# A change to a kernel

A Trainium2 kernel in raw Bass. Each change is traced through the code before it is run; then its result is given, and at the end why.

## The inputs

From the reference program:

~~~python
D_MODEL = 1024
BATCH = 1
SEQ = 512
DEPTH = 1
EPS = 1e-6
D_FF = 2816
MLA_HEADS = 8
QK_NOPE = 64
QK_ROPE = 32
V_DIM = 64
Q_LORA = 384
KV_LORA = 256
ROPE_THETA = 10000.0
DIL_PATTERNS = ((128, 1), (512, 4), (2048, 16))
DIL_GROUPS = len(DIL_PATTERNS)
DIL_HEADS_PER_GROUP = 8
DIL_HEADS = DIL_GROUPS * DIL_HEADS_PER_GROUP
DIL_HEAD_DIM = 64
MAX_DIL = max(r for _, r in DIL_PATTERNS)
NUM_BUCKETS = 32
MAX_DISTANCE = 2048
BLK = 128
MLA_WIDTH = MLA_HEADS * V_DIM
DIL_WIDTH = DIL_HEADS_PER_GROUP * DIL_HEAD_DIM
IN_SIZES = (Q_LORA, KV_LORA, QK_ROPE,
            DIL_HEADS * DIL_HEAD_DIM, DIL_HEADS * DIL_HEAD_DIM, DIL_HEADS * DIL_HEAD_DIM,
            D_MODEL, D_MODEL)
D_IN = int(sum(IN_SIZES))
IN_OFFSETS = tuple(int(v) for v in np.cumsum(IN_SIZES)[:-1])
NEG_INF = -1e30
kernel_name = "hybrid_mla_dilated_gated_macaron"
_drawn_inputs = setup_inputs
def setup_inputs(seed: int = 0) -> dict:
    key = jax.random.key(seed)
    ks = jax.random.split(key, 24)
    def w(k, shape, fan_in):
        return jax.random.normal(k, shape, jnp.float32) * (fan_in ** -0.5)
    def gain(k, shape):
        return 1.0 + 0.02 * jax.random.normal(k, shape, jnp.float32)
    x = jax.random.normal(ks[0], (BATCH, SEQ, D_MODEL), jnp.float32)
    offset = jax.random.randint(ks[1], (BATCH, 1), 0, 4096, dtype=jnp.int32)
    positions = offset + jnp.arange(SEQ, dtype=jnp.int32)[None, :]
    L = DEPTH
    return {
        "x": x,
        "positions": positions,
        "rel_bias": 0.5 * jax.random.normal(ks[2], (NUM_BUCKETS, DIL_HEADS), jnp.float32),
        "norm_final": gain(ks[3], (D_MODEL,)),
        "ffn1_norm": gain(ks[4], (L, D_MODEL)),
        "ffn1_w_gate": w(ks[5], (L, D_MODEL, D_FF), D_MODEL),
        "ffn1_w_up": w(ks[6], (L, D_MODEL, D_FF), D_MODEL),
        "ffn1_w_down": w(ks[7], (L, D_FF, D_MODEL), D_FF),
        "mix_norm": gain(ks[8], (L, D_MODEL)),
        "w_in": w(ks[9], (L, D_MODEL, D_IN), D_MODEL),
        "b_gate": 0.01 * jax.random.normal(ks[10], (L, 2 * D_MODEL), jnp.float32),
        "q_norm": gain(ks[11], (L, Q_LORA)),
        "w_uq": w(ks[12], (L, Q_LORA, MLA_HEADS * (QK_NOPE + QK_ROPE)), Q_LORA),
        "kv_norm": gain(ks[13], (L, KV_LORA)),
        "w_ukv": w(ks[14], (L, KV_LORA, MLA_HEADS * (QK_NOPE + V_DIM)), KV_LORA),
        "w_br_mla": w(ks[15], (L, MLA_WIDTH, D_MODEL), MLA_WIDTH),
        "w_br_dil": w(ks[16], (L, DIL_WIDTH, D_MODEL), DIL_WIDTH),
        "w_out": w(ks[17], (L, D_MODEL, D_MODEL), D_MODEL),
        "ffn2_norm": gain(ks[18], (L, D_MODEL)),
        "ffn2_w_gate": w(ks[19], (L, D_MODEL, D_FF), D_MODEL),
        "ffn2_w_up": w(ks[20], (L, D_MODEL, D_FF), D_MODEL),
        "ffn2_w_down": w(ks[21], (L, D_FF, D_MODEL), D_FF),
    }
def setup_inputs(seed=0):
    import zlib
    import numpy as np
    out = dict(_drawn_inputs(seed))
    spreads = {}
    factors = {'norm_final': 8.997,
     'ffn1_norm': 6.653,
     'mix_norm': 8.0,
     'b_gate': 64.0,
     'q_norm': 8.0,
     'kv_norm': 8.0,
     'ffn2_norm': 20.25}
    for name, (base, spread) in spreads.items():
        noise = np.random.default_rng([zlib.crc32(name.encode()), seed]).standard_normal(out[name].shape)
        drawn = base * np.exp(spread * noise) if base else spread * noise
        out[name] = __import__('jax').numpy.asarray(drawn.astype(out[name].dtype))
    for name, factor in factors.items():
        out[name] = (out[name] * factor).astype(out[name].dtype)
    return out
~~~

## The kernel

This version passes the check below. Parts that the changes do not touch are left out, as marked.

~~~python
import math
from contextlib import ExitStack
import concourse.bass as bass
import numpy as np
from concourse import mybir
F32 = mybir.dt.float32
F32R = mybir.dt.float32r
I32 = mybir.dt.int32
ALU = mybir.AluOpType
ACT = mybir.ActivationFunctionType
AX = mybir.AxisListType
P = 128
SEQ = 512
BLOCKS = SEQ // P
# ... lines 15 to 24 left out
GROUPS, GROUP_HEADS, HEAD_DIM = 3, 8, 64
PAIRS = GROUP_HEADS // 2
DIL_QKV = GROUPS * GROUP_HEADS * HEAD_DIM
NUM_BUCKETS, MAX_DISTANCE = 32, 2048
STRIDES = (1, 4, 16)
NEG_INF = -1e30
MLA_SCALE = QK_DIM ** -0.5
DIL_SCALE = HEAD_DIM ** -0.5
def _few_bits(value, bits, parts):
    out = []
    for _ in range(parts - 1):
# ... lines 36 to 60 left out
        ("up1", 2 * KF, 2 * KF), ("down1", 3 * KM, KM), ("latent", 6, 6), ("mla", 2 * MLA_HEADS, 3 * MLA_HEADS),
        ("dil", 12 * PAIRS, 11 * PAIRS), ("merge", KM, 2 * KM), ("out", KM, KM),
        ("up2", 2 * KF, 2 * KF), ("down2", 3 * KM, KM),
    ):
        PIECES[name], CHUNKS[name] = n, c
        n, c = n + pieces, c + chunks
    PIECES["end"], CHUNKS["end"] = n, c
_lay_out_stream()
def first_chunk(h):
    return CHUNKS["mla"] + 3 * h
# ... lines 71 to 80 stand in the diff
G_FFN1, G_MIX, G_FFN2, G_FINAL, G_Q, G_KV = 0, KM, 2 * KM, 3 * KM, 4 * KM, 4 * KM + KQ
G_BIAS = G_KV + KKV
G_END = G_BIAS + 2 * KM
T5_LEN = (3 * P - 1, 2 * P - 1, 2 * P - 1)
T5_AT = (0, T5_LEN[0], T5_LEN[0] + T5_LEN[1])
T5_END = sum(T5_LEN)
COPIES = 16
DMA_SCRATCH = 8192
SMALL_AT, TILES_AT = (DMA_SCRATCH + 128) // 4, 16384 // 4
def t5_bucket(distance):
    exact = NUM_BUCKETS // 2
    d = np.maximum(distance, 1).astype(np.float32)
    scaled = np.log(d / np.float32(exact)) / np.float32(math.log(MAX_DISTANCE / exact))
    large = exact + (scaled * np.float32(NUM_BUCKETS - exact)).astype(np.int32)
    return np.where(distance < exact, distance, np.minimum(large, NUM_BUCKETS - 1))
# ... lines 96 to 108 stand in the diff
        c[row, C_FREQ] = freq.astype(np.float32)[row % 16]
        cosine = row < QK_DIM
        c[row, C_TURN] = 0.25 if cosine else 0.0
        c[row, C_PHASE] = math.pi / 2 if cosine else 0.0
        c[row, C_SIGN] = -1.0 if QK_DIM <= row < QK_DIM + 16 else 1.0
    c[:, C_EPS] = EPS
    onehot = np.zeros((NUM_BUCKETS, T5_END), np.float32)
    mask = np.full((GROUP_HEADS, T5_END), NEG_INF, np.float32)
    for g, stride in enumerate(STRIDES):
        apart = (T5_LEN[g] + 1) // 2 + (P // 2 if g == 0 else 0) - 1 - np.arange(T5_LEN[g])
        unit = 4 if g == 2 else 1
        ok = (apart >= 0) & (apart <= P) & (apart % unit == 0)
        bucket = t5_bucket(np.maximum(apart, 0) // unit * stride)
        at = T5_AT[g] + np.arange(T5_LEN[g])
        onehot[bucket[ok], at[ok]] = 1.0
        mask[:, at[ok]] = 0.0
    return c, onehot, mask
def decoder_layer(nc, x_t, positions, rel_bias, gains_in, tables, onehot_in, mask_in, ffn, w_latent, w_lora_up,
# ... lines 127 to 138 left out
    def sem(name):
        return ctx.enter_context(nc.semaphore(name))
    with ctx:
        const = sb("const", [P, C_END])
        gains = sb("gains", [P, G_END])
        half_bias = sb("half_bias", [P, 2 * KM])
        stats = sb("stats", [P, 2, GROUPS, 2, 2 * BLOCKS])
        weight = sb("weight", [P, GROUPS, 4 * BLOCKS])
# ... lines 147 to 151 left out
        small = sum(-(-n // 8) * 8 for n in (C_END, G_END, 2 * KM, 2 * GROUPS * 2 * 2 * BLOCKS, GROUPS * 4 * BLOCKS,
# ... lines 153 to 159 left out
        w_lo = sb("w_lo", [P, SPLIT, TILES * P], F32R)
        rstd = sb("rstd", [P, SEQ])
        sumsq = sb("sumsq", [P, SEQ])
        square = sb("square", [P, SEQ])
        work = sb("work", [P, 4, SEQ])
        rope = sb("rope", [P, SEQ])
        rstd_first, rstd_mix, rstd_square, rstd_keys, query_scale, latent_mean, rstd_final = (
            token_rstd[:, n * BLOCKS:(n + 1) * BLOCKS] for n in range(7))
        root_first, root_mix, root_keys, root_query, root_final = (token_root[:, n * BLOCKS:(n + 1) * BLOCKS] for n in range(5))
# ... lines 169 to 175 stand in the diff
        first_squares = shared("first_squares", [P, HALF, 2 * SEQ])
        pair_sum = shared("pair_sum", [P, 2 * SEQ])
        shared("hid_head", [P, KF + KF // 2 - 2 * HALF - 2, SEQ])
        position_i = shared("position_i", [P, SEQ], I32)
        turns = shared("turns", [P, SEQ])
        t5_onehot = shared("t5_onehot", [NUM_BUCKETS, T5_END])
        t5_mask = shared("t5_mask", [GROUP_HEADS, T5_END])
        t5_row = shared("t5_row", [GROUP_HEADS, T5_END])
        t5_rel = shared("t5_rel", [NUM_BUCKETS, GROUPS * GROUP_HEADS])
# ... lines 185 to 203 left out
        dil_q = shared("dil_q", [P, GROUPS, SEQ])
        dil_k = shared("dil_k", [P, GROUPS, SEQ])
        dil_vt = shared("dil_vt", [P, 2, SEQ])
        dil_v = shared("dil_v", [P, GROUPS, BLOCKS, P])
# ... lines 208 to 213 left out
        bank = [ctx.enter_context(nc.psum_tensor(f"bank{i}", [P, SEQ], F32)) for i in range(8)]
        raw_loaded = [sem(f"raw_loaded{i}") for i in range(RAW)]
        hi_ready, lo_ready = sem("hi_ready"), sem("lo_ready")
        piece_done = sem("piece_done")
        inner_done, chunk_taken = sem("inner_done"), sem("chunk_taken")
        x_loaded = [sem(f"x_loaded{k}") for k in range(KM)]
        gains_loaded, scalars_loaded = sem("gains_loaded"), sem("scalars_loaded")
        zeros_ready, position_loaded = sem("zeros_ready"), sem("position_loaded")
        const_loaded, table_loaded = sem("const_loaded"), sem("table_loaded")
        act_rounded, act_split = sem("act_rounded"), sem("act_split")
        squared, sumsq_added = sem("squared"), sem("sumsq_added")
        norm_full, root_ready, rstd_ready = sem("norm_full"), sem("root_ready"), sem("rstd_ready")
        rstd_spread, mean_ready = sem("rstd_spread"), sem("mean_ready")
        half_loaded, half_hi, half_lo = sem("half_loaded"), sem("half_hi"), sem("half_lo")
        pair_added = sem("pair_added")
        silu_ready, hid_rounded, hid_split = sem("silu_ready"), sem("hid_rounded"), sem("hid_split")
        angle_ready, rows_ready = sem("angle_ready"), sem("rows_ready")
        setup_act, setup_pe = sem("setup_act"), sem("setup_pe")
        skew_stored = sem("skew_stored")
        bias_loaded = [sem(f"bias_loaded{g}") for g in range(GROUPS)]
        own = sem("own")
        gate_ready = sem("gate_ready")
        head_ready, mask_ready = sem("head_ready"), sem("mask_ready")
        mla_scores, mla_max, mla_exp, mla_scaled = sem("mla_scores"), sem("mla_max"), sem("mla_exp"), sem("mla_scaled")
        turned, turned_taken, pv_done = sem("turned"), sem("turned_taken"), sem("pv_done")
        mixed_taken = sem("mixed_taken")
# ... lines 240 to 246 stand in the diff
        y_ready, stored = sem("y_ready"), sem("stored")
        def load(sp, s, d, source, tiles):
            if s >= RAW:
                sp.wait_ge(lo_ready, s + d - (RAW - 1))
            sp.dma_start(raw[:, s % RAW, 0:tiles * P], source).then_inc(raw_loaded[s % RAW], 16)
        def split_hi(act, s, d, tiles):
            act.wait_ge(raw_loaded[s % RAW], 16 * (s // RAW + 1) + 16 // RAW * d)
            if s >= SPLIT:
                act.wait_ge(piece_done, s + d - (SPLIT - 1))
# ... lines 256 to 343 left out
        def _(pool):
            pool.wait_ge(raw_loaded[2], 16)
            pool.dma_start(const[:, 0:C_FREQ], tables[:, 0:C_FREQ]).then_inc(const_loaded, 16)
            pool.dma_start(position_i[QK_NOPE:P, :], positions.to_broadcast([P - QK_NOPE, SEQ])).then_inc(position_loaded, 16)
# ... lines 348 to 351 left out
            row = t5_row[:, :].rearrange("h (a n) -> h a n", a=1).to_broadcast([GROUP_HEADS, COPIES, T5_END])
# ... lines 353 to 362 left out
            for k in range(POOL_CHUNKS):
                pool.wait_ge(gain_applied, k + 1)
                pool.wait_ge(rstd_copied, 1)
                nc.gpsimd.tensor_tensor(x[:, k, :], work[:, k, :], rstd[:, :], ALU.mult).then_inc(pool_y_ready, 1)
        @block.tensor
        def _(pe):
# ... lines 369 to 372 left out
            def token_sums(source, out, start=True, stop=True):
                for b in range(BLOCKS):
                    last = nc.tensor.matmul(out[:, b:b + 1], source[:, b * P:(b + 1) * P], ones[:, 0:1],
                                            start=start and b == 0, stop=stop, skip_group_check=True)
                return last
            def spread(n, source, out):
                pe.wait_ge(rstd_ready, n + 1)
                for b in range(BLOCKS):
                    last = nc.tensor.matmul(out[:, b * P:(b + 1) * P], source[:, b:b + 1].to_broadcast([P, P]), ident,
                                            start=True, stop=True, skip_group_check=True)
                last.then_inc(rstd_spread, 1)
            def up_turn(f, turn, i, first=False):
                for q in range(4):
# ... lines 386 to 415 left out
                    if first and f == 0 and q == 3:
                        pe.wait_ge(table_loaded, 48)
                        for g in range(GROUPS):
# ... lines 419 to 444 left out
            for _ in range(WARM_UP):
                nc.tensor.matmul(bank[7][:, :], work[:, 0, 0:P], work[:, 0, :], start=True, stop=True)
# ... lines 447 to 482 left out
            def score(h, i):
# ... lines 484 to 486 left out
                for b, (out, diagonal) in enumerate(((bank[2][:, 0:P], bank[2][:, 0:P]),
# ... lines 488 to 490 left out
                    nc.tensor.matmul(out, mla_q[0:QK_DIM, h % 2, b * P:(b + 1) * P],
                                     mla_k[0:QK_DIM, h % 2, 0:(b + 1) * P], start=True, stop=False, skip_group_check=True)
                    last = nc.tensor.matmul(diagonal, mask_ident[:, :], mask_causal[:, :], start=False, stop=True,
                                            skip_group_check=True)
                last.then_inc(mla_scores, 1)
            def turn_probs(h, i, part):
# ... lines 497 to 499 left out
                at = 0
                for key in ((0,), (1,), (2, 3))[part]:
                    for b in range(key, BLOCKS):
                        row = b * (b + 1) // 2 + key
                        last = nc.tensor.transpose(bank[5 + unit % 2][:, at:at + P], mla_p[:, row * P:(row + 1) * P], ident)
                        at += P
                last.then_inc(turned, 1)
            def attend(h, i):
                for key in range(BLOCKS):
                    part, at = ((0, 0), (1, 4 * P), (2, 7 * P), (2, 9 * P))[key]
                    pe.wait_ge(turned_taken, 4 * h + 2 + part + 8 * i)
                    width = SEQ - key * P
                    for e in range(2):
                        last = nc.tensor.matmul(bank[7][V_DIM * e:V_DIM * (e + 1), key * P:SEQ], mla_v[:, e, key, :],
                                                probs_t[:, e, at:at + width], start=key == 0, stop=key == BLOCKS - 1,
                                                skip_group_check=True)
# ... lines 516 to 545 left out
            def dil_score(g, i):
                if g:
                    pe.wait_ge(dil_taken, 2 * g + 6 * i)
                for b in range(BLOCKS):
                    for e in range(2):
                        rows = slice(HEAD_DIM * e, HEAD_DIM * (e + 1))
                        one, two = (bank[2], bank[3]) if e == 0 else (bank[4], bank[7])
                        if g == 0:
                            out = (one[:, 0:P], one[:, P:3 * P], two[:, 0:2 * P], two[:, 2 * P:SEQ])[b]
                            keys = slice(max(b - 1, 0) * P, (b + 1) * P)
                        else:
                            out, keys = one[:, b * P:(b + 1) * P], tokens(g, b)
                        last = nc.tensor.matmul(out, dil_q[rows, g, tokens(g, b)], dil_k[rows, g, keys],
                                                start=True, stop=True, skip_group_check=True)
# ... lines 560 to 567 left out
            def turn_dil(part, i):
                for e in range(2):
# ... lines 570 to 576 left out
                    for at, column in enumerate(columns):
                        last = nc.tensor.transpose(bank[5 + e][:, at * P:(at + 1) * P],
                                                   dil_p[:, e, column:column + P], ident)
                    last.then_inc(turned, 1)
            def attend_dil(part, i):
                pe.wait_ge(turned_taken, 4 * MLA_HEADS + 2 * part + 8 * i + 2)
                for n in range(2 if part < 2 else BLOCKS):
                    for e in range(2):
                        rows = slice(HEAD_DIM * e, HEAD_DIM * (e + 1))
                        if part < 2:
                            key = 2 * part + n
                            width = min(2 * P, SEQ - key * P)
                            last = nc.tensor.matmul(bank[2][rows, key * P:key * P + width], dil_v[:, 0, key, rows],
                                                    probs_t[:, e, 2 * n * P:2 * n * P + width], start=key == 0, stop=False,
                                                    skip_group_check=True)
                        else:
                            last = nc.tensor.matmul(bank[2][rows, n:SEQ:BLOCKS], dil_v[:, part - 1, n, rows],
                                                    probs_t[:, e, n * P:(n + 1) * P], start=False,
                                                    stop=part == 3 and n == BLOCKS - 1, skip_group_check=True)
                        if n == (1 if part < 2 else BLOCKS - 1):
                            last.then_inc(pv_done, 1)
            def dilated_pair(i, first=False):
# ... lines 599 to 622 left out
                dil_project(4)
                pe.wait_ge(chunk_taken, c + e + 4)
                dil_score(1, i)
                dil_project(5)
                dil_project(6)
                pe.wait_ge(chunk_taken, c + e + 6)
                dil_score(2, i)
                dil_project(7)
                pe.wait_ge(chunk_taken, c + e + 7)
                turn_dil_values(0, i)
# ... lines 633 to 647 stand in the diff
                turn_dil(0, i)
                pe.wait_ge(v_taken, 3 * i + 3)
                for half in range(2):
                    last_gate(half)
                    use(2 * half + 1)
            dilated_pair(0, first=True)
            with pe.Fori(1, PAIRS) as i:
                dilated_pair(i)
            with pe.Fori(0, KM // 4) as i:
# ... lines 657 to 681 left out
        def _(act):
            act.dma_start(gains[:, :], gains_in).then_inc(gains_loaded, 16)
            act.dma_start(const[:, C_FREQ:C_END], tables[:, C_FREQ:C_END]).then_inc(scalars_loaded, 16)
            act.wait_ge(zeros_ready, 1)
            nc.scalar.activation(mla_stats[:, 0, 0:1], work[:, 0, 0:1], ACT.Sqrt)
# ... lines 687 to 696 left out
            def root(n, sums, features, out):
                act.wait_ge(scalars_loaded, 16)
                act.wait_ge(norm_full, n + 1)
                nc.scalar.activation(out, sums, ACT.Sqrt, bias=const[:, C_EPS:C_EPS + 1],
                                     scale=1.0 / features).then_inc(root_ready, 1)
            def up_turn(f, turn, i, first=False, last=False):
                for j in range(2):
# ... lines 704 to 716 left out
                    nc.scalar.activation(work[:, 1, :], work[:, 0, :], ACT.Silu).then_inc(silu_ready, 1)
                    act.wait_ge(chunk_taken, c + 4 * i + 2)
                    nc.scalar.activation(hid_hi[:, bass.ds(2 * i + 2 * turn + j, 1), :],
                                         work[:, 3:4, :], ACT.Copy).then_inc(hid_rounded, 1)
            def down_turn(f, turn, i, gain, final):
                for m in range(4):
# ... lines 723 to 731 left out
                    if final and m == 2:
                        nc.scalar.activation(mla_stats[:, 0, 0:1], const[:, C_EPS:C_EPS + 1], ACT.Sqrt)
                    if gain is None:
                        round_chunk(4 * i + k + before, x[:, chunk, :], None, None)
                        if k < POOL_CHUNKS:
                            nc.scalar.activation(work[:, k, :], x[:, k, :], ACT.Copy,
# ... lines 738 to 767 left out
            nc.scalar.activation(rope[QK_NOPE:P, :], rope[QK_NOPE:P, :], ACT.Sin,
                                 scale=const[QK_NOPE:P, C_SIGN:C_SIGN + 1]).then_inc(setup_act, 1)
            down_turn(0, 0, 0, G_MIX, False)
            down_turn(0, 1, 0, G_MIX, False)
            def mean_root(n, features, out):
                act.wait_ge(mean_ready, n - 1)
                nc.scalar.activation(out, latent_mean, ACT.Sqrt, bias=const[:, C_EPS:C_EPS + 1],
# ... lines 775 to 798 left out
            def gate_tanh(c, k):
                act.wait_ge(chunk_taken, c + 1)
                act.wait_ge(setup_act, 1)
                nc.scalar.activation(gates[:, bass.ds(k, 1), :], work[:, 0:1, :], ACT.Tanh,
# ... lines 803 to 815 left out
            def take_probs(h, i):
                for part, (at, width) in enumerate(((0, 4 * P), (4 * P, 3 * P), (7 * P, 3 * P))):
                    unit = 4 * h + 1 + part
                    act.wait_ge(turned, unit + 8 * i + 1)
                    nc.scalar.copy(probs_t[:, h % 2, at:at + width], bank[5 + unit % 2][:, 0:width]).then_inc(turned_taken, 1)
# ... lines 821 to 838 left out
            def dil_exponentials(g, i):
                for e in range(2):
                    unit = 2 * g + e
                    act.wait_ge(dil_max, unit + 6 * i + 1)
                    for b in range(BLOCKS):
                        first, blocks = ((0, 1), (1, 2), (3, 2), (5, 2))[b] if g == 0 else (3 + 4 * g + b, 1)
                        p = dil_p[:, e, first * P:(first + blocks) * P]
                        order, at = min(g, 1), 2 * b + e
                        nc.scalar.activation(p, p, ACT.Exp, bias=stats[:, 0, g, order, at:at + 1],
                                             accum_out=stats[:, 1, g, order, at:at + 1]).then_inc(dil_exp, 1)
# ... lines 849 to 856 left out
            def dilated_pair(i, first=False):
# ... lines 858 to 867 left out
                act.wait_ge(weight_ready, i + 1)
                nc.scalar.activation(weight[:, :, :], weight[:, :, :], ACT.Exp).then_inc(weight_exp, 1)
# ... lines 870 to 886 left out
            with act.Fori(0, KM // 4) as i:
                for q in range(4):
# ... lines 889 to 891 left out
                    nc.scalar.copy(merged_hi[:, bass.ds(4 * i + q, 1), :], work[:, 2:3, :]).then_inc(merged_rounded, 1)
# ... lines 893 to 906 left out
        def _(dve):
            count = {"before": 0, "turn": 0, "earlier": 0, "per": 0}
            def one():
                count["turn"] += 1
                return 1
            def so_far():
                return count["before"] + count["turn"] + count["earlier"]
            def enter_loop(i, per):
                count.update(before=count["before"] + count["turn"], turn=0, earlier=i * per, per=per)
# ... lines 916 to 918 left out
            def split_scaled(k, source, gain, hi, lo):
                dve.wait_ge(act_rounded, k + 1)
                nc.vector.scalar_tensor_tensor(out=lo, in0=source, scalar=gain, in1=hi.bitcast(F32),
                                               op0=ALU.mult, op1=ALU.subtract).then_inc(act_split, 1)
            def split_chunk(k, source, gain, hi, lo, sums, first):
# ... lines 924 to 928 left out
                else:
                    dve.wait_ge(sumsq_added, k)
                    nc.vector.tensor_tensor(sums, sums, square[:, :], ALU.add).then_inc(sumsq_added, 1)
# ... lines 932 to 935 left out
            def rotation_angles(q):
                rows = slice(QK_NOPE, P)
                a, n = rope[rows, :], turns[rows, :]
                def less_turns(part):
                    dve.wait_ge(own, so_far())
                    nc.vector.scalar_tensor_tensor(out=a, in0=n, scalar=-part, in1=a, op0=ALU.mult,
                                                   op1=ALU.add).then_inc(own, one())
                if q == 0:
                    dve.wait_ge(position_loaded, 16)
                    dve.wait_ge(scalars_loaded, 16)
                    nc.vector.tensor_copy(n, position_i[rows, :]).then_inc(own, one())
                    dve.wait_ge(own, so_far())
                    nc.vector.tensor_scalar(a, n, const[rows, C_FREQ:C_FREQ + 1], None, ALU.mult).then_inc(own, one())
                elif q == 1:
                    dve.wait_ge(own, so_far())
                    nc.vector.tensor_scalar(n, a, 1.0 / (2 * math.pi), const[rows, C_TURN:C_TURN + 1],
                                            ALU.mult, ALU.add).then_inc(own, one())
                    for magic in (1.5 * 2 ** 23, -1.5 * 2 ** 23):
                        dve.wait_ge(own, so_far())
                        nc.vector.tensor_scalar(n, n, magic, None, ALU.add).then_inc(own, one())
# ... lines 956 to 958 left out
                else:
                    dve.wait_ge(own, so_far())
                    nc.vector.tensor_scalar(a, a, const[rows, C_PHASE:C_PHASE + 1], None, ALU.add).then_inc(own, one())
                    dve.wait_ge(own, so_far())
                    nc.vector.tensor_scalar(a, a, 3.1415925, -3.1415925, ALU.min, ALU.max).then_inc(angle_ready, 1)
            def bias_rows():
                dve.wait_ge(setup_pe, 1)
                for g in range(GROUPS):
                    at = slice(T5_AT[g], T5_AT[g] + T5_LEN[g])
                    last = nc.vector.tensor_tensor(t5_row[:, at], bank[4 + g][0:GROUP_HEADS, 0:T5_LEN[g]],
                                                   t5_mask[:, at], ALU.add)
                last.then_inc(rows_ready, 1)
            def up_turn(f, turn, i, first=False, rotate=False, last=False):
                for j in range(2):
# ... lines 973 to 975 left out
                    if first and j == 0:
# ... lines 977 to 980 left out
                        else:
# ... lines 982 to 984 left out
                            nc.vector.tensor_copy(rstd[:, :], bank[7][:, :]).then_inc(own, one())
                            dve.wait_ge(own, so_far())
# ... lines 987 to 991 left out
                    nc.vector.tensor_tensor(work[:, 0, :], bank[c % UP_BANKS][:, :], rstd[:, :], ALU.mult).then_inc(chunk_taken, 1)
# ... lines 993 to 995 left out
                    nc.vector.tensor_tensor(work[:, 2, :], work[:, 1, :], rstd[:, :], ALU.mult).then_inc(own, one())
                    dve.wait_ge(own, so_far())
                    nc.vector.tensor_tensor(work[:, 3, :], bank[(c + 1) % UP_BANKS][:, :], work[:, 2, :], ALU.mult).then_inc(chunk_taken, 1)
# ... lines 999 to 1001 left out
                    nc.vector.tensor_tensor(hid_lo[:, chunk, :], work[:, 3:4, :], hid_hi[:, chunk, :].bitcast(F32),
# ... lines 1003 to 1007 left out
            def down_turn(f, turn, i, gain, final):
                for m in range(4):
# ... lines 1010 to 1018 left out
                    nc.vector.scalar_tensor_tensor(out=x[:, chunk, :], in0=bank[c % UP_BANKS][:, :].rearrange("p (a n) -> p a n", a=1),
                                                   scalar=0.5, in1=x[:, chunk, :],
                                                   op0=ALU.mult, op1=ALU.add).then_inc(chunk_taken, 1)
# ... lines 1022 to 1028 left out
            def clear_sums():
                nc.vector.memset(sumsq[:, :], 0.0).then_inc(own, one())
                dve.wait_ge(own, so_far())
            def gate_take(p, parity, before):
# ... lines 1033 to 1035 left out
                nc.vector.tensor_tensor(work[:, 0, :], bank[parity][:, :], rstd[:, :], ALU.mult).then_inc(chunk_taken, 1)
            nc.vector.memset(work[:, 0, :], 0.0).then_inc(zeros_ready, 1)
# ... lines 1038 to 1050 left out
            nc.vector.tensor_tensor(pair_sum[:, :], first_squares[:, 0, :], first_squares[:, 1, :], ALU.add).then_inc(pair_added, 1)
            split_lo(dve, 2, 0, TILES)
            for j in (2, 3):
                dve.wait_ge(squared, 2 * j + 2)
                dve.wait_ge(pair_added, j - 1)
                nc.vector.tensor_tensor(pair_sum[:, :], pair_sum[:, :], first_squares[:, j, :], ALU.add).then_inc(pair_added, 1)
            dve.wait_ge(pair_added, 3)
            nc.vector.tensor_tensor(sumsq[:, :], pair_sum[:, 0:SEQ], pair_sum[:, SEQ:2 * SEQ], ALU.add).then_inc(sumsq_added, KM)
            up_turn(0, 0, 0, first=True)
            up_turn(0, 1, 0, rotate=True)
            with dve.Fori(0, UP_SAFE) as i:
                enter_loop(i, 2)
# ... lines 1063 to 1065 left out
            with dve.Fori(0, KF // 2 - 3 - UP_SAFE) as i:
                enter_loop(i, 2)
# ... lines 1068 to 1075 left out
            def take_mean(n, sums):
                dve.wait_ge(norm_full, n + 1)
                nc.vector.tensor_tensor(latent_mean, sums, rstd_square, ALU.mult).then_inc(mean_ready, 1)
            def take_root(n, root, scale, out):
                dve.wait_ge(root_ready, n + 1)
                nc.vector.reciprocal(out, root).then_inc(own, one())
                dve.wait_ge(own, so_far())
                nc.vector.scalar_tensor_tensor(out=out, in0=out, scalar=scale, in1=rstd_mix, op0=ALU.mult,
                                               op1=ALU.mult).then_inc(rstd_ready, 1)
                dve.wait_ge(rstd_ready, n + 1)
            split_lo(dve, s + 1, 0, TILES)
            for q in range(5):
                if q != 1:
                    split_lo(dve, s + q + 2, 0, LORA_TILES if q == 4 else TILES)
                if q == 1:
                    reciprocal_root(1, root_mix, rstd_mix)
                    nc.vector.tensor_tensor(rstd_square, rstd_mix, rstd_mix, ALU.mult).then_inc(own, one())
                    split_lo(dve, s + 3, 0, TILES)
                    dve.wait_ge(rstd_spread, 2)
                    nc.vector.tensor_copy(rstd[:, :], bank[7][:, :]).then_inc(own, one())
                    dve.wait_ge(own, so_far())
# ... lines 1097 to 1099 left out
                if q == 4:
                    dve.wait_ge(rstd_spread, 3)
                    nc.vector.tensor_copy(rstd_kv[:, :], bank[4][:, :]).then_inc(own, one())
# ... lines 1103 to 1107 left out
                nc.vector.scalar_tensor_tensor(out=lat_lo[:, n, :], in0=source, scalar=gains[:, G_Q + n:G_Q + n + 1],
                                               in1=lat_hi[:, n, :].bitcast(F32), op0=ALU.mult,
# ... lines 1110 to 1113 left out
                else:
                    dve.wait_ge(sumsq_added, 2 * KM + q)
                    nc.vector.tensor_tensor(sums[:, :], sums[:, :], square[:, :], ALU.add).then_inc(sumsq_added, 1)
                if q == 2:
                    nc.vector.tensor_tensor(work[QK_NOPE:P, 2, :], rope[QK_NOPE:P, :], rstd[QK_NOPE:P, :],
                                            ALU.mult).then_inc(own, one())
            source = bank[(c + 5) % UP_BANKS]
            dve.wait_ge(piece_done, s + 6)
            dve.wait_ge(own, so_far())
            nc.vector.tensor_tensor(mla_k[low, 0, :], source[low, :], work[low, 2, :], ALU.mult).then_inc(own, one())
            nc.vector.tensor_tensor(rotated[low, :], source[high, :], work[high, 2, :], ALU.mult).then_inc(chunk_taken, 1)
# ... lines 1125 to 1127 left out
            dve.wait_ge(own, so_far())
            nc.vector.tensor_tensor(mla_k[low, 0, :], mla_k[low, 0, :], rotated[low, :], ALU.add).then_inc(own, one())
            take_root(3, root_query, MLA_SCALE, query_scale)
            def second_rotary_key():
                dve.wait_ge(own, so_far())
                nc.vector.tensor_copy(mla_k[low, 1, :], mla_k[low, 0, :]).then_inc(own, one())
            def take_query(h, i, parity):
# ... lines 1135 to 1137 left out
                nc.vector.tensor_tensor(out[low, :], bank[parity][low, :], rope[low, :], ALU.mult)
                if h:
                    dve.wait_ge(head_ready, h + 2 * i)
                nc.vector.tensor_tensor(rotated[low, :], bank[parity][high, :], rope[high, :], ALU.mult)\
                  .then_inc(chunk_taken, 1)
            def add_rotated(h, c):
# ... lines 1144 to 1146 left out
                nc.vector.tensor_tensor(out, out, rotated[low, :], ALU.add).then_inc(head_ready, 1)
            def take_key_value(h, parity):
                nc.vector.tensor_tensor(mla_k[0:QK_NOPE, h % 2, :], bank[parity][0:QK_NOPE, :], rstd_kv[0:QK_NOPE, :], ALU.mult)
                nc.vector.tensor_tensor(mla_vt[QK_NOPE:P, :], bank[parity][QK_NOPE:P, :], rstd_kv[QK_NOPE:P, :], ALU.mult)\
                  .then_inc(chunk_taken, 1)
            def maxima(h, i):
                dve.wait_ge(mla_scores, h + 2 * i + 1)
                for b, source in enumerate((bank[2][:, 0:P], bank[3][:, 0:2 * P], bank[2][:, P:SEQ], bank[4][:, :])):
                    last = nc.vector.tensor_reduce(mla_stats[:, 0, b:b + 1], source, AX.X, ALU.max)
                last.then_inc(own, one())
                dve.wait_ge(own, so_far())
                nc.vector.scalar_tensor_tensor(out=mla_stats[:, 1, :], in0=mla_stats[:, 0, :], scalar=-1.0, in1=query_scale,
                                               op0=ALU.mult, op1=ALU.mult).then_inc(mla_max, 1)
            def normalize(h, i):
                dve.wait_ge(mla_exp, 4 * h + 8 * i + 4)
                nc.vector.reciprocal(mla_stats[:, 3, :], mla_stats[:, 2, :]).then_inc(own, one())
                dve.wait_ge(own, so_far())
                for b in range(BLOCKS):
                    row = b * (b + 1) // 2
                    p = mla_p[:, row * P:(row + b + 1) * P]
                    nc.vector.tensor_scalar(p, p, mla_stats[:, 3, b:b + 1], None, ALU.mult).then_inc(mla_scaled, 1)
# ... lines 1168 to 1198 left out
            with dve.Fori(0, PAIRS - 1) as i:
                enter_loop(i, 2 * 2)
# ... lines 1201 to 1205 left out
            def dil_maxima(g, i):
                dve.wait_ge(bias_loaded[g], 16 * (P // COPIES))
                for e in range(2):
                    dve.wait_ge(dil_scores, 2 * g + e + 6 * i + 1)
                    one, two = (bank[2], bank[3]) if e == 0 else (bank[4], bank[7])
                    head = bass.ds(2 * i + e, 1)
                    def biased(out, source, bias):
                        return nc.vector.scalar_tensor_tensor(out=out, in0=source, scalar=DIL_SCALE, in1=bias,
                                                              op0=ALU.mult, op1=ALU.add)
                    p = dil_p[:, e, :]
                    if g == 0:
                        biased(p[:, 0:P].rearrange("p (a n) -> p a n", a=1), one[:, 0:P].rearrange("p (a n) -> p a n", a=1),
                               bias0[:, head, P:2 * P])
                        biased(p[:, P:3 * P].rearrange("p (a n) -> p a n", a=1),
                               one[:, P:3 * P].rearrange("p (a n) -> p a n", a=1), bias0[:, head, :])
                        last = biased(p[:, 3 * P:7 * P].rearrange("p (a n) -> p a n", a=2),
                                      two[:, :].rearrange("p (a n) -> p a n", a=2),
                                      bias0[:, head, :].to_broadcast([P, 2, 2 * P]))
                        spans = ((0, p[:, 0:P].rearrange("p (a n) -> p a n", a=1)),
                                 (1, p[:, P:7 * P].rearrange("p (a n) -> p a n", a=3)))
                    else:
                        first = (3 + 4 * g) * P
                        view = p[:, first:first + SEQ].rearrange("p (a n) -> p a n", a=BLOCKS)
                        last = biased(view, one[:, :].rearrange("p (a n) -> p a n", a=BLOCKS),
                                      bias12[:, g - 1, head, :].to_broadcast([P, BLOCKS, P]))
                        spans = ((0, view),)
                    last.then_inc(dil_taken, 1)
                    dve.wait_ge(dil_taken, 2 * g + e + 6 * i + 1)
                    for b, view in spans:
                        last = nc.vector.tensor_reduce(stats[:, 0, g, min(g, 1), 2 * b + e:2 * (b + view.shape[1]) + e - 1:2],
                                                       view, AX.X, ALU.max, negate=True)
                    last.then_inc(dil_max, 1)
# ... lines 1238 to 1263 stand in the diff
                nc.vector.tensor_tensor(neg_top[:, :], maxima_of[:, 0], maxima_of[:, 1], ALU.min).then_inc(own, one())
                dve.wait_ge(own, so_far())
                nc.vector.tensor_tensor(neg_top[:, :], neg_top[:, :], maxima_of[:, 2], ALU.min).then_inc(own, one())
                dve.wait_ge(own, so_far())
# ... lines 1268 to 1274 stand in the diff
                nc.vector.tensor_reduce(total[:, :], parts.rearrange("p (g n) -> p n g", g=GROUPS), AX.X, ALU.add).then_inc(own, one())
                dve.wait_ge(own, so_far())
                nc.vector.reciprocal(total[:, :], total[:, :]).then_inc(own, one())
                dve.wait_ge(own, so_far())
                inverse = total[:, :].rearrange("p (a n) -> p a n", a=1).to_broadcast([P, GROUPS, 4 * BLOCKS])
                nc.vector.tensor_tensor(weight[:, :, :], weight[:, :, :], inverse, ALU.mult).then_inc(own, one())
                dve.wait_ge(own, so_far())
            def scale_probs(g):
                pieces = ((0, 0, 1, 0, P), (0, 1, 3, P, 2 * P)) if g == 0 else ((1, 0, 4, (3 + 4 * g) * P, P),)
                for e in range(2):
                    for order, b, blocks, first, width in pieces:
                        view = dil_p[:, e, first:first + blocks * width].rearrange("p (b n) -> p b n", b=blocks)
                        at = 8 * order + 2 * b + e
                        by = weight[:, g, at:at + 2 * blocks - 1:2].rearrange("p (b n) -> p b n", n=1)
                        nc.vector.tensor_tensor(view, view, by.to_broadcast([P, blocks, width]),
                                                ALU.mult).then_inc(dil_scaled, 1)
            def dilated_pair(i, first=False):
                s, d, c, e = PIECES["dil"], 12 * i, CHUNKS["dil"], 11 * i
                for q in range(12):
                    tiles = HALF if q in (9, 10) else TILES
                    if q or not first:
                        split_lo(dve, s + q + 1, d, tiles)
                    if q in (3, 5, 7):
                        dil_maxima(q // 2 - 1, i)
                    if q < 6:
                        out = (dil_q, dil_k)[q % 2][:, q // 2, :]
                    else:
                        out = dil_vt[:, q % 2, :]
                    if q == 0 and not first:
# ... lines 1304 to 1310 stand in the diff
                        for g in (1, 2):
                            scale_probs(g)
# ... lines 1313 to 1319 stand in the diff
                if k == PAIRS:
                    take_mixed(2 * PAIRS - 1, PAIRS + 8 * PAIRS, bank[2][:, :])
                dve.wait_ge(mixed_rounded, k + 1)
                nc.vector.tensor_tensor(act_lo[:, k, :], mixed[:, k, :], act_hi[:, k, :].bitcast(F32),
                                        ALU.subtract).then_inc(mixed_split, 1)
            with dve.Fori(0, KM // 4) as i:
                for q in range(4):
                    s, c = PIECES["merge"] + q, CHUNKS["merge"] + 2 * q
                    m = 4 * i + q
                    split_lo(dve, s + 1, 4 * i, TILES)
                    dve.wait_ge(inner_done, MLA_HEADS + q + 4 * i + 1)
                    nc.vector.scalar_tensor_tensor(out=work[:, 0:1, :], in0=gates[:, bass.ds(m, 1), :], scalar=1.0,
                                                   in1=bank[0][:, :].rearrange("p (a n) -> p a n", a=1),
                                                   op0=ALU.add, op1=ALU.mult).then_inc(chunk_taken, 1)
                    dve.wait_ge(piece_done, s + 4 * i + 1)
                    nc.vector.scalar_tensor_tensor(out=work[:, 1:2, :], in0=gates[:, bass.ds(m + KM, 1), :], scalar=1.0,
                                                   in1=bank[1][:, :].rearrange("p (a n) -> p a n", a=1),
                                                   op0=ALU.add, op1=ALU.mult).then_inc(chunk_taken, 1)
                    dve.wait_ge(chunk_taken, c + 8 * i + 2)
                    nc.vector.tensor_tensor(work[:, 2, :], work[:, 0, :], work[:, 1, :], ALU.add).then_inc(merge_ready, 1)
                    dve.wait_ge(merge_ready, q + 4 * i + 1)
                    dve.wait_ge(merged_rounded, q + 4 * i + 1)
                    nc.vector.tensor_tensor(merged_lo[:, bass.ds(m, 1), :], work[:, 2:3, :],
                                            merged_hi[:, bass.ds(m, 1), :].bitcast(F32), ALU.subtract).then_inc(merged_split, 1)
            clear_sums()
            with dve.Fori(0, KM // 4) as i:
                for q in range(4):
# ... lines 1347 to 1350 left out
                    nc.vector.scalar_tensor_tensor(out=x[:, chunk, :], in0=bank[c % 2][:, :].rearrange("p (a n) -> p a n", a=1),
                                                   scalar=0.5, in1=x[:, chunk, :],
                                                   op0=ALU.mult, op1=ALU.add).then_inc(chunk_taken, 1)
# ... lines 1354 to 1357 left out
            with dve.Fori(0, KF // 2 - 2) as i:
                enter_loop(i, 2)
# ... lines 1360 to 1367 left out
            for k in range(POOL_CHUNKS, KM):
                nc.vector.scalar_tensor_tensor(out=x[:, k, :], in0=x[:, k, :], scalar=gains[:, G_FINAL + k:G_FINAL + k + 1],
                                               in1=bank[6][:, :], op0=ALU.mult, op1=ALU.mult).then_inc(y_ready, 1)
# ... lines 1371 to 1373 left out
def _swapped(w):
    half = QK_ROPE // 2
    return np.concatenate([w, w[:, half:], w[:, :half]], axis=1)
def kernel(**inputs):
    import concourse.bacc as bacc
    from concourse.bass_utils import run_bass_kernel_spmd
    given = {k: np.asarray(v) for k, v in inputs.items()}
    arrays = {}
    def put(name, a):
        arrays[name] = np.ascontiguousarray(a)
# ... lines 1384 to 1388 left out
    put("gains", np.concatenate(columns, axis=1))
    for name, a in zip(("tables", "onehot", "t5_masks"), shape_constants()):
        put(name, a)
    for f in ("ffn1", "ffn2"):
        gate, up = (_tiles(given[f"{f}_w_{w}"][0]).reshape(KF, P, 2, HALF, 1, P) for w in ("gate", "up"))
        put(f"{f}_up", np.concatenate([gate, up], axis=4).transpose(0, 2, 1, 3, 4, 5).reshape(2 * KF, P, TILES * P))
# ... lines 1395 to 1397 left out
    put("w_latent", _tiles(np.concatenate([w_in[:, IN_KV:IN_ROPE], w_in[:, :IN_KV], rotary, rotary], axis=1)))
# ... lines 1399 to 1401 left out
    for pair in range(PAIRS):
        def heads(start, g):
            at = start + (g * GROUP_HEADS + 2 * pair) * HEAD_DIM
            return _tiles(w_in[:, at:at + 2 * HEAD_DIM])
        qk = [heads(start, g) for g in range(GROUPS) for start in (IN_Q, IN_K)]
        pairs.append(np.concatenate([*qk, *(heads(IN_V, g) for g in range(GROUPS)), gates[MLA_HEADS + 2 * pair:MLA_HEADS + 2 * pair + 2]]))
    put("w_dil", np.stack(pairs))
# ... lines 1409 to 1411 left out
    for h in range(MLA_HEADS):
        query = np.concatenate([up_q[:, h, :QK_NOPE], _swapped(up_q[:, h, QK_NOPE:])], axis=1)
        rows.append(np.concatenate([_tiles(query)[0], up_kv[h]], axis=1))
    put("w_lora_up", np.stack(rows))
    put("w_branches", np.concatenate([_tiles(given["w_br_mla"][0]), _tiles(given["w_br_dil"][0])], axis=2))
# ... lines 1417 to 1426 left out
    return np.ascontiguousarray(result.reshape(D_MODEL, SEQ).T).reshape(1, SEQ, D_MODEL)
~~~

## The check

Each version is built for the chip and then run in the instruction-level simulator with its race detector on. The run must end, and the outputs must be finite and agree with the reference within bounds. A version can fail by a data race, a semaphore race, a deadlock, NaN or inf, wrong values, a read of memory that it has not written, or a refusal by the build. The simulator fills memory that was never written with NaN and refuses most reads of bytes that still belong to an earlier tile.

## Change 1, to the kernel above

~~~diff
--- before.py
+++ after.py
@@ -71,10 +71,7 @@
 def gate_chunk(h):
     return CHUNKS["mla"] + 3 * h + 5
 LATENTS = (KQ, KQ + 1, 0, 1, 2, None)
-C_IDENT, C_ONES, C_EXPAND, C_FOLD = 0, P, 2 * P, 2 * P + SEQ
-C_MOD = C_FOLD + SEQ
-C_DIV = C_MOD + BLOCKS
-C_CAUSAL = C_DIV + BLOCKS
+C_IDENT, C_ONES, C_CAUSAL = 0, P, 2 * P
 C_FREQ = C_CAUSAL + P
 C_TURN, C_PHASE, C_SIGN, C_EPS = C_FREQ + 1, C_FREQ + 2, C_FREQ + 3, C_FREQ + 4
 C_END = C_FREQ + 5
@@ -96,13 +93,8 @@
 def shape_constants():
     c = np.zeros((P, C_END), np.float32)
     p = np.arange(P)
-    j = np.arange(SEQ)
     c[:, C_IDENT:C_IDENT + P] = np.eye(P)
     c[:, C_ONES:C_ONES + P] = 1.0
-    c[:, C_EXPAND:C_EXPAND + SEQ] = p[:, None] == j[None, :] // 4
-    c[:, C_MOD:C_MOD + BLOCKS] = p[:, None] % 4 == np.arange(4)
-    c[:, C_FOLD:C_FOLD + SEQ] = p[:, None] == (4 * (j % P) + j // P)[None, :] % P
-    c[:, C_DIV:C_DIV + BLOCKS] = p[:, None] // 32 == np.arange(4)
     c[:, C_CAUSAL:C_CAUSAL + P] = np.where(p[None, :] <= p[:, None], 0.0, NEG_INF)
     freq = 1.0 / ROPE_THETA ** (np.arange(0, QK_ROPE, 2, dtype=np.float32) / np.float32(QK_ROPE))
     for row in range(QK_NOPE, P):
@@ -169,7 +161,11 @@
         ident = const[:, C_IDENT:C_IDENT + P]
         ones = const[:, C_ONES:C_ONES + P]
         causal = const[:, C_CAUSAL:C_CAUSAL + P]
-        exchanged = work[:, 3, 0:6 * 4 * 2 * BLOCKS]
+        SQ = 32
+        parts = work[:, 3, 0:GROUPS * 4 * BLOCKS]
+        squares = work[:, 3, 2 * SQ:3 * SQ]
+        by_stat = work[0:SQ, 3, 4 * SQ:8 * SQ].rearrange("i (v t) -> i v t", v=BLOCKS)
+        by_token = work[0:SQ, 3, 8 * SQ:12 * SQ]
         hid_hi = shared("hid_hi", [P, KF, SEQ], F32R)
         hid_lo = shared("hid_lo", [P, KF, SEQ], F32R)
         give_back(2)
@@ -240,7 +236,7 @@
         dil_scores, dil_taken = sem("dil_scores"), sem("dil_taken")
         dil_max, dil_exp, dil_scaled = sem("dil_max"), sem("dil_exp"), sem("dil_scaled")
         v_turned, v_taken = sem("v_turned"), sem("v_taken")
-        stats_moved, weight_ready, weight_exp = sem("stats_moved"), sem("weight_ready"), sem("weight_exp")
+        weight_ready, weight_exp = sem("weight_ready"), sem("weight_exp")
         mixed_rounded, mixed_split = sem("mixed_rounded"), sem("mixed_split")
         merge_ready, merged_rounded, merged_split = sem("merge_ready"), sem("merged_rounded"), sem("merged_split")
         gain_applied, rstd_copied, pool_y_ready = sem("gain_applied"), sem("rstd_copied"), sem("pool_y_ready")
@@ -633,15 +629,6 @@
                 dil_project(8)
                 pe.wait_ge(chunk_taken, c + e + 8)
                 turn_dil_values(1, i)
-                pe.wait_ge(dil_exp, 24 * i + 24)
-                for b in range(BLOCKS):
-                    nc.tensor.matmul(bank[7][:, b * 16:(b + 1) * 16], const[:, C_FOLD + b * P:C_FOLD + (b + 1) * P],
-                                     stats[:, :, 0, 0, :], start=True, stop=True, skip_group_check=True)
-                for b in range(BLOCKS):
-                    last = nc.tensor.matmul(bank[7][:, 64 + b * 32:96 + b * 32],
-                                            const[:, C_EXPAND + b * P:C_EXPAND + (b + 1) * P],
-                                            stats[:, :, 1:3, 1, :], start=True, stop=True, skip_group_check=True)
-                last.then_inc(stats_moved, 1)
                 dil_project(9)
                 pe.wait_ge(chunk_taken, c + e + 9)
                 turn_dil_values(2, i)
@@ -1238,26 +1225,41 @@
             def take_projection(out, s, d, parity):
                 dve.wait_ge(piece_done, s + d + 1)
                 nc.vector.tensor_tensor(out, bank[parity][:, :], rstd[:, :], ALU.mult).then_inc(chunk_taken, 1)
+            def fold_stats(i):
+                dve.wait_ge(dil_exp, 24 * i + 8)
+                nc.vector.transpose(squares, stats[:, :, 0, :, :].rearrange("p t o n -> p t (o n)")).then_inc(own, one())
+                dve.wait_ge(own, so_far())
+                for u in range(BLOCKS):
+                    last = nc.vector.tensor_copy(by_stat[:, :, 8 * u:8 * u + 8],
+                                                 squares[SQ * u:SQ * (u + 1), :].rearrange("i (q v) -> i v q", v=BLOCKS))
+                last.then_inc(own, one())
+                dve.wait_ge(own, so_far())
+                nc.vector.transpose(by_token, work[0:SQ, 3, 4 * SQ:8 * SQ]).then_inc(own, one())
+                dve.wait_ge(own, so_far())
+                for b in range(BLOCKS):
+                    source = by_token.rearrange("q (v t n) -> q t v n", v=BLOCKS, t=2)[:, :, :, 2 * b:2 * b + 2]
+                    last = nc.vector.tensor_copy(
+                        stats[SQ * b:SQ * (b + 1), :, 0, 1, :].rearrange("q t (v e) -> q t v e", e=2), source)
+                last.then_inc(own, one())
+            def expand_stats(i):
+                dve.wait_ge(dil_exp, 24 * i + 24)
+                dve.wait_ge(own, so_far())
+                for b in range(BLOCKS):
+                    for t in range(2):
+                        target = by_token.rearrange("q (v t g b e) -> q b t g v e", v=BLOCKS, b=BLOCKS, t=2, g=2)
+                        last = nc.vector.tensor_copy(
+                            target[:, b, t], stats[SQ * b:SQ * (b + 1), t, 1:3, 1, :].rearrange("q g (v e) -> q g v e", e=2))
+                last.then_inc(own, one())
+                dve.wait_ge(own, so_far())
+                nc.vector.transpose(work[0:SQ, 3, 4 * SQ:8 * SQ], by_token).then_inc(own, one())
+                dve.wait_ge(own, so_far())
+                for u in range(BLOCKS):
+                    last = nc.vector.tensor_copy(squares[SQ * u:SQ * (u + 1), :].rearrange("i (q v) -> i v q", v=BLOCKS),
+                                                 by_stat[:, :, 8 * u:8 * u + 8])
+                last.then_inc(own, one())
+                dve.wait_ge(own, so_far())
+                nc.vector.transpose(stats[:, :, 1:3, 0, :], squares).then_inc(own, one())
             def group_weights(i):
-                dve.wait_ge(stats_moved, i + 1)
-                moved = exchanged
-                mod, div = const[:, C_MOD:C_MOD + BLOCKS], const[:, C_DIV:C_DIV + BLOCKS]
-                for at, n, mask in ((0, 8, div), (64, 16, mod)):
-                    size = n * 8
-                    view = "p (r k e) -> p r k e"
-                    nc.vector.tensor_tensor(
-                        moved[:, at:at + size].rearrange(view, k=BLOCKS, e=2),
-                        bank[7][:, at:at + size].rearrange(view, k=BLOCKS, e=2),
-                        mask.rearrange("p (a k e) -> p a k e", a=1, e=1).to_broadcast([P, n, BLOCKS, 2]), ALU.mult).then_inc(own, one())
-                dve.wait_ge(own, so_far())
-                for t in range(2):
-                    for e in range(2):
-                        source = moved[:, 0:64].rearrange("p (a t k e) -> p t e a k", a=BLOCKS, t=2, e=2)[:, t, e]
-                        nc.vector.tensor_reduce(stats[:, t, 0, 1, e:8:2], source, AX.X, ALU.add)
-                        for g in (1, 2):
-                            source = moved[:, 64:192].rearrange("p (b t g k e) -> p t g e b k", b=BLOCKS, t=2, g=2, e=2)
-                            last = nc.vector.tensor_reduce(stats[:, t, g, 0, e:8:2], source[:, t, g - 1, e], AX.X, ALU.add)
-                last.then_inc(own, one())
                 dve.wait_ge(own, so_far())
                 maxima_of = stats[:, 0, :, :, :].rearrange("p g o n -> p g (o n)")
                 sums_of = stats[:, 1, :, :, :].rearrange("p g o n -> p g (o n)")
@@ -1268,7 +1270,6 @@
                 top = neg_top[:, :].rearrange("p (a n) -> p a n", a=1).to_broadcast([P, GROUPS, 4 * BLOCKS])
                 nc.vector.tensor_tensor(weight[:, :, :], top, maxima_of, ALU.subtract).then_inc(weight_ready, 1)
                 dve.wait_ge(weight_exp, i + 1)
-                parts = exchanged[:, 0:GROUPS * 4 * BLOCKS]
                 nc.vector.tensor_tensor(parts.rearrange("p (g n) -> p g n", g=GROUPS), weight[:, :, :],
                                                     sums_of, ALU.mult).then_inc(own, one())
                 dve.wait_ge(own, so_far())
@@ -1304,7 +1305,10 @@
                         take_mixed(PAIRS - 1 + i, PAIRS + 8 * i, bank[2][:, :])
                     if q < 9:
                         take_projection(out, s + q, d, (c + q) % 2)
+                    if q == 5:
+                        fold_stats(i)
                     if q == 9:
+                        expand_stats(i)
                         group_weights(i)
                         scale_probs(0)
                         gate_take(s + d + 10, (c + 9) % 2, MLA_HEADS + 2 * i)
@@ -1313,7 +1317,7 @@
                 gate_take(s + d + 12, 4, MLA_HEADS + 2 * i + 1)
             dilated_pair(0, first=True)
             with dve.Fori(1, PAIRS) as i:
-                enter_loop(i - 1, 2 + 1 + 2 + 4)
+                enter_loop(i - 1, 4 + 4 + 2 + 4)
                 dilated_pair(i)
             leave_loop(PAIRS - 1)
             for k in range(2 * PAIRS):
~~~

### Trace

1. Hunks in order.
 - Constants: C_EXPAND, C_FOLD, C_MOD and C_DIV go, and C_CAUSAL becomes 2 * P. `const` narrows by 2 * 512 + 8 = 1032 columns.
 - `shape_constants`: the four fills go.
 - Views: `exchanged` goes. `parts` = work[:, 3, 0:48], `squares` = work[:, 3, 64:96], `by_stat` = work[0:32, 3, 128:256] as [32, 4, 32], `by_token` = work[0:32, 3, 256:384].
 - Semaphores: `stats_moved` goes.
 - PE: the `dil_exp` wait and eight matmuls into bank[7] go.
 - DVE: `fold_stats` and `expand_stats` are added, and the matmul-output half of `group_weights` goes.
 - `parts` assignment: moved to the views.
 - Calls: `fold_stats(i)` at q == 5, `expand_stats(i)` at q == 9.
 - `enter_loop` count: 9 becomes 14.

2. Constants. Do the remaining printed lines name a removed column? `ident`, `ones` and `causal` use kept names, and C_FREQ follows C_CAUSAL + P. The Pool DMA covers `0:C_FREQ` and the ACT DMA `C_FREQ:C_END`, so every column is still loaded. The buffer shrinks, so space is not at risk.

3. Count of `own`. `fold_stats` calls `one()` four times: transpose, copies, transpose, copies. `expand_stats` also calls it four times. `group_weights` retains two for `neg_top`, then `parts`, `total`, reciprocal and `weight`: four. The sum is 14, equal to `4 + 4 + 2 + 4`. The old sum was 2 masks + 1 reduction + 2 + 4 = 9, which agrees with the passing line. Loop waits on `so_far()` therefore stay exact for trips i = 1, 2 and 3.

4. Index map of the fold. Group 0 holds token 128b + r at partition r, column 2b + e, order 0. The target is token 4p + v at partition p, column 2v + e.
 - The first transpose gives squares[32u + j, c] = stats[32u + c, j], with j = 16t + 8o + n.
 - The copy gives by_stat[j, v, 8u + q] = squares[32u + j, 4q + v]. For u = 3, q = 7, v = 3 this is source partition 127 and Q = 31.
 - The second transpose gives by_token[Q, 32v + j], because VectorE transposes each 32×32 block separately, as the Trainium skill's VectorE page says.
 - The last copy takes n = 2b, 2b + 1, which are columns 0 to 7, order 0, into stats[32b + Q, t, 0, 1, 2v + e]. With b = 1, Q = 0, v = 2 the token is 128 + 2 = 130, and 4 * 32 + 2 = 130. The map is right.

5. Index map of the expansion. target[q, b, t, g, v, e] takes stats[32b + q, t, 1 + g, 1, 2v + e]; the rearrangement names v, t, g, b, e, in total 4·2·2·4·2 = 128 columns, all written by the eight copies. After the transpose, row (t g b e) is the statistic; the copies fill `squares`; the last transpose puts statistic (t, g, 2b + e) at partition 32u + 4q + v. For b = 2, q = 5, v = 1, u = 0 the token is 256 + 21 = 277, and 4 * (64 + 5) + 1 = 277. The values agree.

6. Who writes each byte that `fold_stats` reads? The first read is `nc.vector.transpose(squares, stats[:, :, 0, :, :].rearrange("p t o n -> p t (o n)"))`. It reads 2 * 2 * 8 = 32 columns per partition: both orders of group 0.
 - Order 0, t = 0 comes from `dil_maxima(0, i)` with `min(g, 1)` = 0.
 - Order 0, t = 1 comes from ACT's `accum_out=stats[:, 1, g, order, at:at + 1]`, order 0.
 - Order 1 of group 0 has one printed writer: the last copy of `fold_stats`, `stats[SQ * b:SQ * (b + 1), :, 0, 1, :]`.
 In `dilated_pair(0, first=True)` that copy comes three steps after the transpose. Sixteen of the 32 columns are thus read before any write.

7. Does something initialise them? The printed memsets cover `work[:, 0, :]` and `sumsq`. `stats` is its own `sb` buffer, and no DMA shown targets it. The removed code wrote stats[:, t, 0, 1] with its reduction before `maxima_of` read it, and its matmuls read only `stats[:, :, 0, 0, :]` and `stats[:, :, 1:3, 1, :]`, so it needed no clearing. The diff adds none. Lines 1038 to 1050 and others are left out and could hold one; the printed lines do not show it.

8. Does the stray half reach a result? by_token columns with n = 8 to 15 are never selected by `2 * b:2 * b + 2`, so the final numbers would be right. If the read were let through, it would still take NaN fill through `squares`, both copies and the second transpose. In trips i = 1 to 3 the columns hold the previous pair's values, so only the first pair is exposed. The expansion reads only `stats[..., 1:3, 1, :]`, all written by then.

9. Ordering with ACT. `dve.wait_ge(dil_exp, 24 * i + 8)` counts two e times four b of group 0, 8 increments per group in group order, so both statistics of group 0 are in. ACT may run group 1 meanwhile, on g = 1 elements, disjoint from those read. `dil_exp` 24 * i + 24 precedes the expansion. The next pair's writes to group 0 follow DVE's own waits and `dil_max`.

10. Could the earlier wait at q == 5 lock? ACT must reach its group 0 exponentials without needing a later DVE `split_lo`. DVE has already released `dil_max` at q == 3, and ACT's order is in left-out lines 858 to 867, so this stays open but shows no cycle.

11. The scratch in work[:, 3] lies apart from `parts` (0:48), and `gate_take` uses work[:, 0]. Copies between quadrants have one SBUF input each, so the two-input quadrant hang on the VectorE page does not arise. The removed PE wait: `turn_dil` follows the scaled probabilities by unseen lines, and bank[7] loses a writer and its reader together.

12. Weighing. Arithmetic, counts and ordering hold. The certain fault on printed lines is the first pair's transpose over stats[:, :, 0, 1, :], met on every schedule before any other. It would be reported as a read of never-written memory, or less likely as NaN on the way. A clearing of `stats` in unseen lines would let the version pass; the unseen ACT order is a lesser risk. The forecast is failure by the unwritten read.

Verdict before the run: it reads memory that it has not written, or goes out of bounds (chance of passing: 30 in 100).

### Result

The version read memory that it had not written, or went out of bounds.

~~~text
RuntimeError: Attempt to read data for sbuf tensor stats (id: 9) accessed memory that's partially uninitialized
~~~

## Trying a fix

Step 6 found it: the partially uninitialized tensor `stats` is the input of `fold_stats`' first transpose, whose order 1 half of group 0 is unwritten in pair 0. The transpose needs 32 columns, so that half must be written earlier; DVE's opening memset is the simplest place.

~~~diff
--- before.py
+++ after.py
@@ -1022,4 +1022,5 @@
                     dve.wait_ge(gate_ready, before)
                 nc.vector.tensor_tensor(work[:, 0, :], bank[parity][:, :], rstd[:, :], ALU.mult).then_inc(chunk_taken, 1)
+            nc.vector.memset(stats[:, :, 0, 1, :], 0.0)
             nc.vector.memset(work[:, 0, :], 0.0).then_inc(zeros_ready, 1)
             for k in range(KM):
~~~

The memset writes the missing 16 columns before anything else on DVE, and the many later DVE waits on increments that follow it order it before the fold. It adds no increment, so the count of 14 stands, and ACT never writes those columns. The remaining risks are ones the stop hid: the wait at `q == 5` against the unseen ACT order, and the transposes with multi-dimensional operands. Chance of passing: 72 in 100.

The patched version passed the check.

The run confirms that the cleared columns end the complaint and that the fold and expansion then pass; it was not run on a chip. The patch ends the unwritten read with one memset, adds no wait and gives up nothing of the change. It alters no result, because the cleared columns are dropped later, so it only quiets the check. "so that half must be written earlier" is too strong: copying order 0 into a 32-column scratch whose other half is cleared would also serve the transpose. No other printed place needs mending.

## Why change 1 failed

The deciding rule comes from the check: no read by a VectorE transpose of memory that the version has not written, whether or not the values are used later. The old kernel was protected because its matmuls read only `stats[:, :, 0, 0, :]` and `stats[:, :, 1:3, 1, :]`, and a reduction wrote order 1 of group 0 before `maxima_of` read it.

On a chip (not run) the stale columns would only be moved and dropped, since the transposes and copies do no arithmetic on them and `source` never selects them: only the checker objects.

The trace in hindsight. The forecast was right. Step 6 decided it, and step 8 rightly found the sixteen columns unused. One detail of step 8 is false: the fill would not go through "both copies", because the last copy selects only columns n = 0 to 7, as that step itself says; if the read were let through, it would go through `squares`, the first copy and the second transpose. Steps 3, 4 and 5 hold on a recount: `own` is 4 + 4 + 2 + 4 = 14 per pair against 9 before, and the index maps agree at tokens 130 and 277.

Step 7 rested on left-out lines, 1038 to 1050 among them; the message shows that none of them clears these columns in time. Step 10 was left open on the unseen ACT order; the patched version keeps `fold_stats(i)` at q == 5 and ends its run, so that order does not lock.

To carry over. When a narrow read is replaced by a block transpose padded to 32 columns, list the writer of every column in the source view for the first trip, including columns whose results are later dropped.
